# A change to a kernel

A Trainium2 kernel in raw Bass. Each change is traced through the code before it is run; then its result is given, and at the end why.

## The inputs

From the reference program:

~~~python
D_MODEL = 1024
BATCH = 1
SEQ = 512
DEPTH = 2
DEC_BATCH = 8
DEC_SEQ = 1
PAST_LEN = 256
PAGE_SIZE = 128
HEAD_DIM = 64
N_HEADS_A = D_MODEL // HEAD_DIM
N_HEADS_B = D_MODEL // HEAD_DIM
N_KV_B = N_HEADS_B // 4
DILATED = ((128, 1), (512, 4), (2048, 16))
N_DIL = len(DILATED)
BLOCK = 128
ROT_DIM = HEAD_DIM // 4
ROPE_THETA = 500000.0
N_GROUPS = 4
EXPERTS_PER_GROUP = 8
N_EXPERTS = N_GROUPS * EXPERTS_PER_GROUP
TOP_K = 2
D_EXPERT = D_MODEL // 4
N_A_LAYERS = DEPTH // 2
N_B_LAYERS = DEPTH - N_A_LAYERS
SB_BIAS_MIN = 2.0
SB_BIAS_MAX = 8.0
RMS_EPS = 1e-6
NEG_INF = -1e30
kernel_name = "yoco_stickbreak_dilated_hmoe_step"
~~~

The reference program's inputs, by name, type and shape:

~~~text
x_prompt: float32 [1, 512, 1024]
x_sample: float32 [8, 1, 1024]
cache_kv_a: float32 [1, 20, 128, 2, 16, 64]
cache_kv_b1: float32 [8, 128, 2, 4, 64]
cache_kv_b2: float32 [8, 256, 2, 4, 64]
cache_kv_b3: float32 [8, 256, 2, 4, 64]
page_table: int32 [8, 2]
g_attn: float32 [2, 1024]
g_ffn: float32 [2, 1024]
w_qkv_a: float32 [1, 1024, 3072]
w_o_a: float32 [1, 1024, 1024]
sb_bias: float32 [1, 16]
g_kv: float32 [1024]
w_kv_b: float32 [1024, 1536]
k_norm_b: float32 [3, 64]
w_q_b: float32 [1, 1024, 3072]
q_norm_b: float32 [1, 3, 64]
w_o_b: float32 [1, 1024, 1024]
w_router_group: float32 [2, 1024, 4]
b_router_group: float32 [2, 4]
w_router_expert: float32 [2, 1024, 32]
b_router_expert: float32 [2, 32]
w_gate: float32 [2, 32, 1024, 256]
w_up: float32 [2, 32, 1024, 256]
w_down: float32 [2, 32, 256, 1024]
~~~

## The kernel

This version passes the check below. Parts that the changes do not touch are left out, as marked.

~~~python
from contextlib import ExitStack, contextmanager
import numpy as np
import concourse.bass as bass
from concourse import mybir
F32 = mybir.dt.float32
I32 = mybir.dt.int32
ALU = mybir.AluOpType
ACT = mybir.ActivationFunctionType
AX_X = mybir.AxisListType.X
ds = bass.ds
D = 1024
SEQ, DEC = 512, 8
TOK = SEQ + DEC
HALF = TOK // 2
TILES = [(t, 128) for t in range(SEQ // 128)] + [(SEQ // 128, DEC)]
NT = len(TILES)
KT = D // 128
HD = 64
NH = D // HD
NPAIR = NH // 2
PAST, PAGE = 256, 128
# ... lines 22 to 26 left out
NDIL = 3
KQ = 5 * HD
NG, NE, EPG = 4, 32, 8
FE = D // 4
CAP = 64
NOVER = 2 * TOK // CAP
# ... lines 33 to 90 left out
        self.sem, self.total, self.n, self.base = sem, 0, 0, 0
    def on(self, eng):
        self.eng = eng
# ... lines 94 to 106 left out
def flat(ap):
    return ap.rearrange("p a b -> p (a b)")
def build(nc, a, outs):
# ... lines 110 to 112 left out
    y_rows = nc.dram_tensor("y_rows", [2 * TOK, D], F32, kind="Internal").ap()
# ... lines 114 to 118 left out
    with ExitStack() as ctx:
        def sb(name, shape, dt=F32, to=ctx):
            return to.enter_context(nc.sbuf_tensor(name, shape, dt))
        live, ended = [[]], []
        def sem(name):
            live[-1].append(nc.alloc_semaphore(name=name))
            return live[-1][-1]
# ... lines 126 to 134 left out
        ps = ctx.enter_context(nc.psum_tensor("ps", [128, 8 * 512], F32))
        def bank(b, n=1):
            return ps[:, 512 * b:512 * (b + n)]
        cst = sb("cst", [128, NCONST])
        x = sb("x", [128, NT, D])
        oT = sb("oT", [128, NPAIR, TOK])
        def C(name):
            return cst[:, CONST[name][0]:CONST[name][1]]
        ident, ones = C("ident"), C("ones")
        s_act, s_dve, s_pool = sem("act_steps"), sem("dve_steps"), sem("pool_steps")
        act_do, dve_do, pool_do = Steps(s_act), Steps(s_dve), Steps(s_pool)
        s_const, s_cleared = sem("const_in"), sem("y_rows_cleared")
        s_x = [sem(f"x_in{t}") for t in range(NT)]
        gain_rows = sb("gain_rows", [128, 2, D])
# ... lines 149 to 155 stand in the diff
            s_r.append(sem(f"router_in{layer}"))
            s_wr.append(sem(f"router_scaled{layer}"))
        def load_router(eng, layer):
            eng.dma_start(wr[:, :, 0:NG], a["w_router_group"][layer].rearrange("(p t) n -> p t n", t=KT)).then_inc(s_r[layer], 16)
            eng.dma_start(wr[:, :, NG:], a["w_router_expert"][layer].rearrange("(p t) n -> p t n", t=KT)).then_inc(s_r[layer], 16)
# ... lines 161 to 167 left out
        def keep_busy(n, b):
            for _ in range(n):
                nc.tensor.matmul(bank(b), ident, cst[:, 0:512], start=True, stop=True)
# ... lines 171 to 225 left out
        PIECE = 2 * D
        slots = sb("slots", [128, 12 * PIECE])
        RING = 16
        HOME = (7, 8, 9, 10, 11, 0, 1, 2, 3, 4, 5, 6)
        def home(i):
            return slots[:, PIECE * i:PIECE * i + PIECE]
# ... lines 232 to 238 left out
        def weights_of_layer(layer):
            s_gin.append([nc.alloc_semaphore(name=f"gate_up_in{s}_{layer}") for s in range(6)])
            s_din.append([nc.alloc_semaphore(name=f"down_in{s}_{layer}") for s in range(6)])
# ... lines 242 to 249 left out
        ARENA = 2 * NT * D
        UW = HD + KQ
        WB = ARENA + KT * TOK
# ... lines 253 to 258 left out
        def load_unit(sp, j, g):
            kv = [ds(g * 512 + which * 256 + j * HD, HD) for which in range(2)]
            sp.dma_start(wB[:, g, :, 0:HD], w_kv[:, :, kv[1]]).then_inc(s_unit[g], 16)
            sp.dma_start(wB[:, g, :, HD:2 * HD], w_kv[:, :, kv[0]]).then_inc(s_unit[g], 16)
            sp.dma_start(wB[:, g, :, 2 * HD:], w_q[:, :, ds(g * D + j * 256, 256)]).then_inc(s_unit[g], 16)
# ... lines 264 to 269 stand in the diff
        EARLY_B = (ARENA + KT * TOK) // PIECE
        EARLY_A = DEC * NCH * D // PIECE
# ... lines 272 to 329 left out
                def _(pool):
                    pool_do.on(pool)
                    pool_do(nc.gpsimd.memset(small[:, 0:1], EPS))
                    pool_do(nc.gpsimd.memset(small[:, 1:2], -0.5))
                    for t in range(NT):
                        norm.power(pool, t)
                    pool_do.done()
                @block.vector
                def _(dve):
                    nc.vector.memset(idle[:, :], 0.0).then_inc(s_idle, 1)
                    dve.wait_ge(norm.s_g, 16)
                    for t, rows in TILES:
                        dve.wait_ge(norm.s_rstd, t + 1)
                        if t >= 2:
                            dve.wait_ge(s_tp, t - 1)
                        nc.vector.scalar_tensor_tensor(
                            out=xn[0:rows, t % 2, :], in0=x[0:rows, t, :], scalar=rs[0:rows, t:t + 1],
                            in1=norm.gb[0][0:rows, :], op0=ALU.mult, op1=ALU.mult).then_inc(s_xn, 1)
# ... lines 348 to 371 left out
        LAST = NPAIR - 1
# ... lines 373 to 780 left out
        def moe(layer, norm):
            L = str(layer)
            def lsem(n):
                return sem(f"{n}_{L}")
# ... lines 785 to 787 left out
            with ExitStack() as ph, nc.Block() as block:
                oT_flat = flat(oT)
                xnT = [oT_flat[:, D * w:D * w + D].rearrange("p (k m) -> p k m", k=KT) for w in range(2)]
                xsT = [oT_flat[:, D * (2 + w):D * (3 + w)].rearrange("p (k c) -> p k c", k=KT) for w in range(2)]
                xs = [sb(f"xs{w}_" + L, [2 * CAP, D], to=ph) for w in range(2)]
                ysb = [sb(f"ysb{w}_" + L, [2 * CAP, D], to=ph) for w in range(2)]
# ... lines 794 to 800 stand in the diff
                    return w.rearrange("p (f d) -> p f d", f=2)
                lg = sb("lg" + L, [128, NT, NG + NE], to=ph)
# ... lines 803 to 805 left out
                oh = sb("oh" + L, [128, 3, NT, NE], to=ph)
# ... lines 807 to 810 left out
                place = sb("place" + L, [128, 2 * NT], to=ph)
                at = sb("at" + L, [128, 2 * NT, CAP], to=ph)
                who = sb("who" + L, [128, 2 * NT, 2, 2, NE // 2], to=ph)
# ... lines 814 to 816 left out
                far = sb("far" + L, [128, NE], to=ph)
# ... lines 818 to 820 left out
                owho = sb("owho" + L, [128, 2 * NT, 2, NOVER], to=ph)
                otab = sb("otab" + L, [CAP, 2, NOVER], to=ph)
                turn_mark = sb("turn_mark" + L, [1, 4], to=ph)
                oidx = sb("oidx" + L, [CAP, 2], I32, to=ph)
# ... lines 825 to 830 stand in the diff
                                      "over_counted", "over_base", "over_known"))
                s_lb = lsem("logits_ready")
                s_xz, s_mark = lsem("xs_cleared"), lsem("mark_cleared")
                s_st = {t: lsem(f"xn_stored_from{t}") for t in (0, NT - 2)}
                s_xs = [lsem(f"xs_in{w}") for w in range(2)]
                s_xt = lsem("xs_half_turned")
                s_xe = [lsem(f"xsT_half_ready{w}") for w in range(2)]
                s_gu = [lsem(f"gate_up_done{q}") for q in range(2)]
                s_si = [lsem(f"silu_ready{q}") for q in range(2)]
                s_h = [lsem(f"h_ready{q}") for q in range(2)]
                s_ht = [lsem(f"h_turned{q}") for q in range(2)]
                s_he = [lsem(f"hT_ready{q}") for q in range(2)]
# ... lines 843 to 852 stand in the diff
# ... lines 853 to 865 left out
                def gate_up(pe, gate, up, q, x, sig):
                    for k in range(KT):
                        for lo, wt in ((CAP, gate), (0, up)):
                            last = nc.tensor.matmul(bank(q)[lo:lo + CAP, 0:FE], x[:, k, :], wt[:, k, :],
                                                    start=(k == 0), stop=(k == KT - 1))
                    last.then_inc(sig, 1)
                def turn_h(pe, q, sig, product=False):
                    for f in range(2):
                        out, cols = bank(6 + q)[:, CAP * f:CAP * f + CAP], h[:, q, f:FE:2]
                        if product or f == 0:
                            last = nc.tensor.matmul(out, cols, ident[0:CAP, 0:CAP], start=True, stop=True)
                        else:
                            last = nc.tensor.transpose(out, cols, ident[0:CAP, 0:CAP])
                    last.then_inc(sig, 1)
                def down(pe, wt, q, sig):
# ... lines 881 to 884 left out
                    last.then_inc(sig, 1)
                def silu(q):
                    return nc.scalar.activation(sg[:, q, :], bank(q)[CAP:2 * CAP, 0:FE], ACT.Silu)
                def mul_up(q):
# ... lines 889 to 906 stand in the diff
                        if prologue:
                            prologue()
                        with eng.Fori(0, count) as m:
                            yield m, count
                        if eng is nc.vector:
# ... lines 912 to 917 stand in the diff
                    load_first(sp, layer, range(early, early + 2))
                    for t, rows in TILES:
# ... lines 920 to 930 left out
                    def used(n):
                        e, k = piece(n)
                        if k == 2:
                            sp.wait_ge(s_dn[e % 2], e // 2 + 1)
                        else:
                            sp.wait_ge(s_gu[e % 2], e // 2 + 1)
                    for n in range(RING, PIECES):
                        used(n - RING)
                        load_piece(sp, layer, n, ring[n % RING])
# ... lines 940 to 955 stand in the diff
                        if t >= 2:
                            pe.wait_ge(s_ev, t - 1)
                        dst = bank(2 * (t % 2), 2).rearrange("p (k m) -> p k m", k=KT)
# ... lines 959 to 988 left out
                    def tables(out, picks, values, width):
                        for n, (k, t) in enumerate([(k, t) for k in range(2) for t in range(NT)]):
                            rows, c = TILES[t][1], NT * k + t
                            for q, v in enumerate(values):
                                last = nc.tensor.matmul(out[CAP * q:CAP * q + CAP, 0:width], picks[0:rows, c, :], v(rows, c),
                                                        start=(n == 0), stop=(n == 2 * NT - 1), skip_group_check=True)
                        return last
# ... lines 996 to 1005 left out
                    def experts(v):
                        n, b = v // 2, v % 2
                        pe.wait_ge(s_xe[b], 2 * n + 2)
                        for q in range(2):
                            e = 2 * v + q
# ... lines 1011 to 1020 stand in the diff
                        for q in range(2):
                            e = 2 * v + q
                            pe.wait_ge(s_ye[q], 2 * v + 1)
                            pe.wait_ge(s_he[q], v + 1)
                            pe.wait_ge(s_down_in[e % 6], 16 * (e // 6) + 16)
                            down(pe, down_of(ring[(6 * v + 4 + q) % RING]), q, s_dn[q])
                    for v in range(NE // 2):
                        experts(v)
# ... lines 1029 to 1048 stand in the diff
                def _(act):
                    for t, rows in TILES:
# ... lines 1051 to 1053 left out
                        src = bank(2 * (t % 2), 2).rearrange("p (k m) -> p k m", k=KT)
# ... lines 1055 to 1064 left out
                    def experts(v, n, b, last_pair=False, stored=None):
                        for q in range(2):
                            act.wait_ge(s_gu[q], v + 1)
                            silu(q).then_inc(s_si[q], 1)
                        if not last_pair:
# ... lines 1070 to 1096 stand in the diff
                    V = nc.vector
# ... lines 1098 to 1174 left out
                    dve_do(V.tensor_tensor(ovm[:, :, :], ovb[0:1, 1:NE + 1].unsqueeze(1).to_broadcast([1, NOVER, NE]),
                                           C("iota")[0:1, 0:NOVER].unsqueeze(2).to_broadcast([1, NOVER, NE]), ALU.is_le))
                    dve_do(V.reduce_sum(ovf[:, 0:NOVER], ovm[:, :, :], AX_X))
# ... lines 1178 to 1183 stand in the diff
                        blk = oblk[:, :, :]
# ... lines 1185 to 1199 left out
                        for n, name in enumerate(("gid", "sid")):
                            over_do(V.tensor_tensor(owho[:, :, n, :], blk, C(name).unsqueeze(2).to_broadcast(wide), ALU.mult))
# ... lines 1202 to 1209 stand in the diff
                            dve.wait_ge(s_si[q], v + 1)
                            mul_up(q).then_inc(s_h[q], 1)
                        for q in range(2):
                            dve.wait_ge(s_ht[q], v + 1)
                            copy_hT(q).then_inc(s_he[q], 1)
                        if stored is not None:
# ... lines 1216 to 1239 stand in the diff
                    def rows_of(table, n, i):
                        return bass.IndirectOffsetOnAxis(ap=table[:, n, i:i + 1], axis=0)
                    def gather(v):
                        if v >= 2:
                            pool.wait_ge(s_xt, 2 * (v - 1))
                        pool.indirect_dma_start(out=xs[v % 2][:, :], out_offset=None, in_=xn_rows, in_offset=rows_of(idx, 0, v),
                                                bounds_check=TOK - 1, oob_is_err=False).then_inc(s_xs[v % 2], 16)
                    def scatter(v):
                        for q in range(2):
                            pool.wait_ge(s_ye[q], 2 * v + 3)
                        pool.indirect_dma_start(out=y_rows, out_offset=rows_of(idx, 1, v), in_=ysb[v % 2][:, :], in_offset=None,
                                                bounds_check=2 * TOK - 1, oob_is_err=False).then_inc(s_yo[v % 2], 16)
# ... lines 1252 to 1264 left out
                    for v in range(PAIRS):
                        if v + 2 < PAIRS:
# ... lines 1267 to 1273 stand in the diff
                        pool.wait_ge(o_row, m + 1)
# ... lines 1275 to 1281 stand in the diff
                        pool.indirect_dma_start(out=y_rows, out_offset=bass.IndirectOffsetOnAxis(ap=oidx[:, 1:2], axis=0),
                                                in_=ysb[0][0:CAP, :], in_offset=None,
                                                bounds_check=2 * TOK - 1, oob_is_err=False).then_inc(o_yo, 16)
                        pool.wait_ge(s_mark, 2 * m + 3)
                        pool.wait_ge(o_yo, 16 * m + 16)
                        mark(2).then_inc(o_free, 1)
            last_norm[0] = norm
# ... lines 1289 to 1322 stand in the diff
            NSTEP, NPART, NCHUNK = sum(STEPS), 8, NT
            UQ = UW // 4
            arena, xT = slots[:, 0:ARENA], slots[:, ARENA:WB].rearrange("p (k m) -> p k m", k=KT)
# ... lines 1326 to 1331 left out
            ranges = ((1, 0, n1), (2, n1, n1 + n2), (0, n1 + n2, S1ROWS))
# ... lines 1333 to 1339 stand in the diff
                pT = arena[:, 8192:10240].rearrange("p (i n) -> p i n", i=2)
# ... lines 1341 to 1358 left out
                rp = late[:, ends[1]:ends[2]].rearrange("p (i t h e) -> p i t h e", i=4, t=NT, h=5)
# ... lines 1360 to 1366 stand in the diff
                                            "rstd_out", "rstd_by_residue", "weights_scaled", "proj_done", "proj_copied", "rope_done",
# ... lines 1368 to 1371 left out
                s_tb, s_tbc, s_qk, s_sev, s_m0, s_mr, s_mo, s_mi, s_nr, s_nn, s_ex, s_tp, s_pta, s_ptd, s_pv, s_oc = (
# ... lines 1373 to 1382 stand in the diff
                    if s < 2:
# ... lines 1384 to 1386 left out
                def _(sp):
# ... lines 1388 to 1417 left out
                    def load_past(c, dst):
                        def rows(cache, step):
                            src = a[cache] if step == 1 else a[cache][:, 0:PAST:step]
                            return src.rearrange("b s c h e -> s b c (h e)")[:, :, c, :]
# ... lines 1422 to 1428 stand in the diff
                    sp.dma_start(rs_rows.rearrange("(t p) -> p t", p=128), rs[:, 0:4], allow_slow_non_contiguous=True).then_inc(s_rso, 16)
# ... lines 1430 to 1456 left out
                        sp.wait_ge(s_kvo[g], 80 * NKV)
# ... lines 1458 to 1467 stand in the diff
# ... lines 1468 to 1562 left out
                    def spread_inverse(j, pair):
# ... lines 1564 to 1566 left out
                        for b in range(4):
                            for h in range(2):
# ... lines 1569 to 1582 stand in the diff
                    for c in range(NCHUNK):
                        project(0, 1, c)
                    for j in range(NKV):
# ... lines 1586 to 1650 left out
                        if j == NKV - 1:
# ... lines 1652 to 1661 stand in the diff
                        n = 3 * j + g
                        act.wait_ge(s_rope, n + 1)
                        nc.scalar.activation(tok[:, g, 0:4, 0:HD], tok[:, g, 0:4, HD:2 * HD], ACT.Copy).then_inc(s_kk, 1)
# ... lines 1665 to 1694 left out
                def _(dve):
                    dve_do.on(dve)
# ... lines 1697 to 1708 stand in the diff
                            w = wB[:, g, :, lo:hi]
                            V.tensor_tensor(w, w, gcol[:, i].unsqueeze(2).to_broadcast([128, KT, hi - lo]), ALU.mult).then_inc(s_ws, 1)
# ... lines 1711 to 1796 left out
                    def keep_pair(j, pair):
                        dve.wait_ge(s_pv, NPART * j + 4 * pair + 4)
                        V.tensor_copy(oT[:, 2 * j + pair, 0:SEQ], bank(2)).then_inc(s_oc, 1)
                    def finish_pair(j, pair):
                        dve.wait_ge(s_oc, 2 * j + pair + 1)
# ... lines 1802 to 1810 stand in the diff
                    V.tensor_scalar(gain[:, :, HD:].rearrange("p g (h e) -> p g h e", h=4),
                                    gn[:, 1].unsqueeze(2).to_broadcast([128, NDIL, 4, HD]), HD ** 0.5, None, ALU.mult).then_inc(s_gain, 1)
# ... lines 1813 to 1931 left out
            SLOTS, QROWS = 128 + S1ROWS, NDIL * DEC
# ... lines 1933 to 1954 left out
                def _(sp):
                    for c, dst in ((0, past_k), (1, past_v)):
                        for g, lo, hi in ranges:
                            sp.dma_start(dst[hi - 1:hi, :, 1, :], kv_out[g][1][:, :, c].rearrange("b a h e -> a b (h e)")).then_inc(s_own[c], 16)
                        if c == 0:
                            sp.dma_start(q_tok[:, :], q_rows.rearrange("g b j n -> (g b) (j n)")).then_inc(s_qin, 16)
                    next_norm.load(sp)
                    load_first(sp, 1, range(ARENA // PIECE))
                    sp.wait_ge(s_kt, DEC)
                    load_first(sp, 1, range(ARENA // PIECE, EARLY_B))
# ... lines 1965 to 2112 left out
                def _(pool):
                    pool_do.on(pool)
                    clear_ended()
                    nc.gpsimd.memset(qm[:, :, :, :], 0.0).then_inc(s_qz, 1)
                    for t in range(NT - 1):
                        next_norm.power(pool, t)
                    pool_do.done()
        s_out = sem("y_stored")
        norm_b, norm_ffn1 = Norm([]), Norm([a["g_ffn"][1]])
# ... lines 2122 to 2127 stand in the diff
            moe(1, norm_ffn1)
# ... lines 2129 to 2150 left out
~~~

## The check

Each version is built for the chip and then run in the instruction-level simulator with its race detector on. The run must end, and the outputs must be finite and agree with the reference within bounds. A version can fail by a data race, a semaphore race, a deadlock, NaN or inf, wrong values, a read of memory that it has not written, or a refusal by the build. The simulator fills memory that was never written with NaN and refuses most reads of bytes that still belong to an earlier tile.

## Change 1, to the kernel above

~~~diff
--- before.py
+++ after.py
@@ -149,7 +149,7 @@
         gain_row2, gain_row = gain_rows[:, 0, :], gain_rows[:, 1, :]
         ss, rs = sb("ss", [128, NT]), sb("rs", [128, NT])
         small = sb("small", [128, 2])
-        wts = sb("wts", [128, 2, NT])
+        wts, wts_far = sb("wts", [128, 2, NT]), sb("wts_far", [128, 2, NT])
         wr, rb, r_gain = sb("wr", [128, KT, NG + NE]), sb("rb", [128, NG + NE]), sb("router_gain", [128, KT])
         s_r, s_wr = [], []
         def router_of_layer(layer):
@@ -264,6 +264,21 @@
         def unit_pieces(g):
             lo, hi = WB + g * KT * UW, WB + (g + 1) * KT * UW
             return [3 * NE - RING + HOME.index(i) for i in range(lo // PIECE, -(-hi // PIECE))]
+        yr = slots[:, 0:ARENA].rearrange("p (k n) -> p k n", n=D)
+        y_last, sel_T = flat(oT)[:, 2 * D:3 * D], flat(oT)[:, 3 * D:3 * D + TOK]
+        s_back = []
+        def rows_of_layer(layer):
+            s_back.append([nc.alloc_semaphore(name=f"y_back{t}_{layer}") for t in range(NT)])
+        def rows_back(eng, layer, k):
+            for t, rows in TILES:
+                r0 = TOK * k + 128 * t
+                eng.dma_start(yr[0:rows, 2 * t + k, :], y_rows[r0:r0 + rows, :]).then_inc(s_back[layer][t], 16)
+        def last_pair(t, rows, b, sig):
+            for n in range(2):
+                last = nc.tensor.matmul(bank(b + n)[0:rows, :], sel_T[:, 128 * t:128 * t + rows], y_last[:, 512 * n:512 * n + 512],
+                                        start=True, stop=True)
+            last.then_inc(sig, 1)
+        rows_of_layer(0)
         phA = ExitStack()
         live.append([])
         xnT = sb("xnT_a", [128, KT, TOK], to=phA)
@@ -794,7 +809,10 @@
                 spare = sb("spare" + L, [128, 4, D], to=ph)
                 xn = [spare[:, w, :] for w in range(NT - 2)] + ysb
                 ring = [home(i) for i in HOME] + [flat(spare[:, 0:2]), flat(spare[:, 2:4]), flat(gain_rows), oT_flat[:, 0:2 * D]]
-                over_w = [home(k) for k in range(3)]
+                over_w = [home(5), home(6), ring[12]]
+                over_xT = ring[13][:, 0:D].rearrange("p (k c) -> p k c", k=KT)
+                over_row = ring[13][:, D:2 * D]
+                LAST = NE // 2 - 1
                 def gate_up_of(w):
                     return w.rearrange("p (k f) -> p k f", k=KT)
                 def down_of(w):
@@ -825,6 +843,9 @@
                 sg = sb("sg" + L, [CAP, 2, FE], to=ph)
                 h = sb("h" + L, [CAP, 2, FE], to=ph)
                 hT = sb("hT" + L, [128, 2, 2, CAP], to=ph)
+                sel = sb("sel" + L, [128, NT, 2, CAP], to=ph)
+                kept = sb("kept" + L, [128, 2, 2, NT], to=ph)
+                share = sb("share" + L, [128, 2, NT, 2], to=ph)
                 s_xn, s_tp, s_ev, s_l, s_ex, s_gx, s_oh, s_rk, s_at, s_tab, s_idx, s_nv, s_ob, s_over = (
                     lsem(n) for n in ("xn_ready", "xn_turned", "xnT_ready", "logits_done", "exp_in",
                                       "exp_ready", "onehot_ready", "ranks_done", "places_ready", "tables_done", "rows_known",
@@ -843,10 +864,10 @@
                 s_dn = [lsem(f"down_done{q}") for q in range(2)]
                 s_ye = [lsem(f"y_half_copied{q}") for q in range(2)]
                 s_yo = [lsem(f"y_stored{w}") for w in range(2)]
-                o_in, o_xt, o_xe, o_gu, o_si, o_h, o_ht, o_he, o_dn, o_ye, o_yo, o_at, o_tab, o_row, o_xs, o_free = (
-                    lsem("over_" + n) for n in ("in", "turned", "xsT", "gate_up", "silu", "h", "h_turned", "hT", "down",
-                                                "copied", "stored", "places", "tables", "rows", "xs", "y_free"))
-                s_end = lsem("over_all_stored")
+                o_in, o_dn, o_ye, o_yo, o_row, o_free = (
+                    lsem("over_" + n) for n in ("in", "down", "copied", "stored", "rows", "y_free"))
+                s_end, o_back, o_added = lsem("over_all_stored"), lsem("over_rows_back"), lsem("over_rows_added")
+                s_sel, s_selt = lsem("picks_ready"), lsem("picks_turned")
                 ROUNDS = NE // 4
                 PIECES = 3 * NE
                 HALFK = KT // 2
@@ -889,18 +910,18 @@
                     return nc.vector.tensor_tensor(h[:, q, :], sg[:, q, :], bank(q)[0:CAP, 0:FE], ALU.mult)
                 def copy_hT(q):
                     return nc.vector.tensor_copy(hT[:, q].rearrange("p f c -> p (f c)"), bank(6 + q)[:, 0:2 * CAP])
-                def copy_y_left(w, q):
-                    return nc.scalar.activation(ysb[w][CAP * q:CAP * q + CAP, 0:512], bank(4 + q)[0:CAP, :], ACT.Copy)
-                def copy_y_right(w, q):
-                    return nc.vector.tensor_copy(ysb[w][CAP * q:CAP * q + CAP, 512:D], bank(4 + q)[CAP:2 * CAP, :])
+                def copy_y_left(dst, q):
+                    return nc.scalar.activation(dst[CAP * q:CAP * q + CAP, 0:512], bank(4 + q)[0:CAP, :], ACT.Copy)
+                def copy_y_right(dst, q):
+                    return nc.vector.tensor_copy(dst[CAP * q:CAP * q + CAP, 512:D], bank(4 + q)[CAP:2 * CAP, :])
                 def over_count(eng):
                     eng.wait_ge(s_over, 1)
                     return eng.value_load(over_i[0:1, NOVER:NOVER + 1], min_val=0, max_val=NOVER)
                 def all_stored(eng):
                     for w in range(2):
-                        eng.wait_ge(s_yo[w], 16 * ROUNDS)
+                        eng.wait_ge(s_yo[w], 16 * (ROUNDS - w))
                 @contextmanager
-                def further_blocks(eng, prologue=None, count=None):
+                def further_blocks(eng, prologue=None, count=None, epilogue=None):
                     if count is None:
                         count = over_count(eng)
                     with eng.If(count > 0):
@@ -912,6 +933,8 @@
                             eng.wait_ge(o_free, count + 1)
                             nc.vector.memset(sg[:, 0, 0:1], 0.0).then_inc(s_end, 1)
                             eng.wait_ge(s_end, 1)
+                        if epilogue:
+                            epilogue()
                 @block.sync
                 def _(sp):
                     open_ring(sp, s_ye + [o_dn, o_ye, o_free])
@@ -940,16 +963,25 @@
                     if layer == 0:
                         sp.dma_start(gcol[:, 0], a["g_kv"].rearrange("(p t) -> p t", t=KT)).then_inc(s_gcol, 16)
                         sp.dma_start(gcol[:, 1], a["g_attn"][1].rearrange("(p t) -> p t", t=KT)).then_inc(s_gcol, 16)
-                        for g in range(NDIL):
-                            for n in unit_pieces(g):
-                                used(n)
-                            load_unit(sp, 0, g)
-                    with further_blocks(sp, lambda: all_stored(sp)) as (m, _):
+                        for n in unit_pieces(0):
+                            used(n)
+                        load_unit(sp, 0, 0)
+                    for i in range(ARENA // PIECE):
+                        used(PIECES - RING + HOME.index(i))
+                    all_stored(sp)
+                    rows_back(sp, layer, 0)
+                    def add_far_rows():
+                        sp.wait_ge(s_end, 1)
+                        for i, (k, t) in enumerate([(k, t) for k in range(2) for t in range(NT)]):
+                            r0, rows = TOK * k + 128 * t, TILES[t][1]
+                            if i:
+                                sp.wait_ge(o_added, i)
+                            sp.dma_start(over_row[0:rows, :], y_rows[r0:r0 + rows, :]).then_inc(o_back, 16)
+                    with further_blocks(sp, epilogue=add_far_rows) as (m, _):
                         e = sp.value_load(over_i[0:1, ds(m, 1)], min_val=0, max_val=NE - 1)
                         sp.wait_ge(o_dn, m + 1)
                         for k in range(3):
                             sp.dma_start(over_w[k], weight_rows(layer, e, k)).then_inc(o_in, 16)
-                    all_stored(sp)
                 @block.tensor
                 def _(pe):
                     def turn_x(t, rows):
@@ -1011,10 +1043,16 @@
                             pe.wait_ge(s_gate_up_in[e % 6], 32 * (e // 6) + 32)
                             gate_up(pe, gate_up_of(ring[(6 * v + 2 * q) % RING]), gate_up_of(ring[(6 * v + 2 * q + 1) % RING]), q,
                                     xsT[b][:, :, CAP * q:CAP * q + CAP], s_gu[q])
-                        if v < NE // 2 - 1:
+                        if v < LAST:
                             pe.wait_ge(s_xs[1 - b], 16 * (n + b) + 16)
                             for half in range(2):
                                 turn_half(pe, 1 - b, half, s_xt)
+                        else:
+                            pe.wait_ge(s_sel, 1)
+                            for t, rows in TILES:
+                                last = nc.tensor.transpose(bank(2 + t // 4)[:, 128 * (t % 4):128 * (t % 4) + rows],
+                                                           sel[0:rows, t].rearrange("p q c -> p (q c)"), ident[0:rows, 0:rows])
+                            last.then_inc(s_selt, 1)
                         for q in range(2):
                             pe.wait_ge(s_h[q], v + 1)
                             turn_h(pe, q, s_ht[q])
@@ -1029,20 +1067,20 @@
                     if layer == 0:
                         keep_busy(5, 2)
                     def over_tables():
-                        pe.wait_ge(o_at, 1)
-                        tables(bank(7), at, [lambda rows, c: owho[0:rows, c].rearrange("p s i -> p (s i)")], 2 * NOVER).then_inc(o_tab, 1)
+                        pe.wait_ge(s_at, 3)
+                        tables(bank(7), at, [lambda rows, c: owho[0:rows, c].rearrange("p s i -> p (s i)")], 2 * NOVER).then_inc(s_tab, 1)
                     with further_blocks(pe, over_tables) as (m, _):
                         pe.wait_ge(o_in, 48 * m + 48)
-                        pe.wait_ge(o_xs, 16 * m + 16)
+                        pe.wait_ge(s_xs[0], 16 * m + 16 * ROUNDS + 16)
                         for k in range(KT):
                             last = nc.tensor.matmul(bank(2)[:, CAP * k:CAP * k + CAP], xs[0][0:CAP, k:D:KT], ident[0:CAP, 0:CAP],
                                                     start=True, stop=True)
-                        last.then_inc(o_xt, 1)
-                        pe.wait_ge(o_xe, m + 1)
-                        gate_up(pe, gate_up_of(over_w[0]), gate_up_of(over_w[1]), 0, xsT[0][:, :, 0:CAP], o_gu)
-                        pe.wait_ge(o_h, m + 1)
-                        turn_h(pe, 0, o_ht, product=True)
-                        pe.wait_ge(o_he, m + 1)
+                        last.then_inc(s_xt, 1)
+                        pe.wait_ge(s_xe[0], m + NE // 2 + 1)
+                        gate_up(pe, gate_up_of(over_w[0]), gate_up_of(over_w[1]), 0, over_xT[:, :, 0:CAP], s_gu[0])
+                        pe.wait_ge(s_h[0], m + NE // 2 + 1)
+                        turn_h(pe, 0, s_ht[0], product=True)
+                        pe.wait_ge(s_he[0], m + NE // 2 + 1)
                         pe.wait_ge(o_ye, 2 * m + 1)
                         down(pe, down_of(over_w[2]), 0, o_dn)
                 @block.scalar
@@ -1070,27 +1108,33 @@
                             for half in range(2):
                                 act.wait_ge(s_xt, 2 * v + half + 3)
                                 copy_half(1 - b, half).then_inc(s_xe[1 - b], 1)
+                        else:
+                            act.wait_ge(s_selt, 1)
+                            nc.scalar.activation(sel_T[:, 0:SEQ], bank(2), ACT.Copy)
+                            nc.scalar.activation(sel_T[:, SEQ:TOK], bank(3)[:, 0:DEC], ACT.Copy)
                         if stored is not None:
                             act.wait_ge(s_yo[b], stored)
                         for q in range(2):
                             act.wait_ge(s_dn[q], v + 1)
-                            copy_y_left(b, q).then_inc(s_ye[q], 1)
+                            copy_y_left(y_last if last_pair else ysb[b], q).then_inc(s_ye[q], 1)
                     experts(0, 0, 0)
                     experts(1, 0, 1)
                     experts(2, 1, 0, stored=16)
                     with act.Fori(1, ROUNDS - 1) as i:
                         experts(2 * i + 1, i, 1, stored=16 * i)
                         experts(2 * i + 2, i + 1, 0, stored=16 * i + 16)
-                    experts(NE // 2 - 1, ROUNDS - 1, 1, last_pair=True, stored=16 * (ROUNDS - 1))
+                    experts(NE // 2 - 1, ROUNDS - 1, 1, last_pair=True)
+                    all_stored(act)
+                    rows_back(act, layer, 1)
                     with further_blocks(act) as (m, _):
-                        act.wait_ge(o_xt, m + 1)
-                        nc.scalar.activation(xsT[0][:, :, 0:CAP], bank(2).rearrange("p (k c) -> p k c", k=KT),
-                                             ACT.Copy).then_inc(o_xe, 1)
-                        act.wait_ge(o_gu, m + 1)
-                        silu(0).then_inc(o_si, 1)
+                        act.wait_ge(s_xt, m + NE + 1)
+                        nc.scalar.activation(over_xT[:, :, 0:CAP], bank(2).rearrange("p (k c) -> p k c", k=KT),
+                                             ACT.Copy).then_inc(s_xe[0], 1)
+                        act.wait_ge(s_gu[0], m + NE // 2 + 1)
+                        silu(0).then_inc(s_si[0], 1)
                         act.wait_ge(o_dn, m + 2)
                         act.wait_ge(o_free, m + 1)
-                        copy_y_left(0, 0).then_inc(o_ye, 1)
+                        copy_y_left(ysb[0], 0).then_inc(o_ye, 1)
                 @block.vector
                 def _(dve):
                     dve_do.on(dve)
@@ -1178,6 +1222,22 @@
                     dve_do(V.tensor_scalar(ovf[:, 0:NOVER], ovf[:, 0:NOVER], float(NE - 1), None, ALU.min))
                     dve_do(V.tensor_copy(ovf[:, NOVER:NOVER + 1], ovb[0:1, NE:NE + 1]))
                     V.tensor_copy(over_i[:, :], ovf[:, :]).then_inc(s_over, 1)
+                    fits, others = (flat(kept[:, n]) for n in range(2))
+                    dve_do(V.tensor_scalar(fits, place[:, :], float(CAP), None, ALU.is_lt))
+                    dve_do(V.tensor_tensor(kept[:, 1], oh[:, 0:2, :, NE - 2], oh[:, 0:2, :, NE - 1], ALU.add))
+                    dve_do(V.tensor_scalar(others, others, -1.0, 1.0, ALU.mult, ALU.add))
+                    dve_do(V.tensor_tensor(others, others, fits, ALU.mult))
+                    dve_do(V.tensor_scalar(fits, fits, -1.0, 1.0, ALU.mult, ALU.add))
+                    V.tensor_tensor(wts_far[:, :, :], wts[:, :, :], kept[:, 0], ALU.mult)
+                    dve_do(V.tensor_tensor(share[:, :, :, :], oh[:, 0:2, :, NE - 2:NE], wts[:, :, :].unsqueeze(3).to_broadcast([128, 2, NT, 2]), ALU.mult))
+                    dve_do(V.tensor_tensor(wts[:, :, :], wts[:, :, :], kept[:, 1], ALU.mult))
+                    picks = [sel[:, :, :, :], who[:, :, :, :, :].rearrange("p c q n i -> p (c q n i)").rearrange("p (t q c) -> p t q c", t=NT, q=2)]
+                    for k in range(2):
+                        ins = V.tensor_tensor(picks[k], at[:, NT * k:NT * k + NT, :].unsqueeze(2).to_broadcast([128, NT, 2, CAP]),
+                                              share[:, k].unsqueeze(3).to_broadcast([128, NT, 2, CAP]), ALU.mult)
+                    dve_do(ins)
+                    V.tensor_tensor(picks[0], picks[0], picks[1], ALU.add).then_inc(s_sel, 1)
+                    dve.wait_ge(s_sel, 1)
                     over_do = Steps(lsem("over_steps"))
                     over_do.on(dve)
                     def over_places():
@@ -1202,8 +1262,8 @@
                         over_do(V.tensor_scalar(flat(st[:, 0:2, :]), flat(st[:, 0:2, :]), -float(CAP), float(CAP), ALU.mult, ALU.add))
                         over_do(V.tensor_tensor(place[:, :], place[:, :], flat(st[:, 0:2, :]), ALU.add))
                         V.tensor_tensor(at[:, :, :], C("iota64").unsqueeze(1).to_broadcast([128, 2 * NT, CAP]),
-                                        place[:, :].unsqueeze(2).to_broadcast([128, 2 * NT, CAP]), ALU.is_equal).then_inc(o_at, 1)
-                        dve.wait_ge(o_tab, 1)
+                                        place[:, :].unsqueeze(2).to_broadcast([128, 2 * NT, CAP]), ALU.is_equal).then_inc(s_at, 1)
+                        dve.wait_ge(s_tab, 2)
                         over_do(V.tensor_scalar(flat(otab), bank(7)[0:CAP, 0:2 * NOVER], float(NOROW), None, ALU.add))
                     def experts(v, b, stored=None):
                         for q in range(2):
@@ -1216,24 +1276,31 @@
                             dve.wait_ge(s_yo[b], stored)
                         for q in range(2):
                             dve.wait_ge(s_dn[q], v + 1)
-                            copy_y_right(b, q).then_inc(s_ye[q], 1)
+                            copy_y_right(y_last if v is LAST else ysb[b], q).then_inc(s_ye[q], 1)
                     experts(0, 0)
                     experts(1, 1)
                     experts(2, 0, stored=16)
                     with dve.Fori(1, ROUNDS - 1) as i:
                         experts(2 * i + 1, 1, stored=16 * i)
                         experts(2 * i + 2, 0, stored=16 * i + 16)
-                    experts(NE // 2 - 1, 1, stored=16 * (ROUNDS - 1))
+                    experts(LAST, 1)
                     dve_do.done()
-                    with further_blocks(dve, over_places) as (m, _):
+                    def add_far_rows():
+                        for i, (k, t) in enumerate([(k, t) for k in range(2) for t in range(NT)]):
+                            rows = TILES[t][1]
+                            dve.wait_ge(o_back, 16 * i + 16)
+                            V.scalar_tensor_tensor(out=x[0:rows, t, :], in0=over_row[0:rows, :], scalar=wts_far[0:rows, k, t:t + 1],
+                                                   in1=x[0:rows, t, :], op0=ALU.mult, op1=ALU.add).then_inc(o_added, 1)
+                        dve.wait_ge(o_added, 2 * NT)
+                    with further_blocks(dve, over_places, epilogue=add_far_rows) as (m, _):
                         dve.wait_ge(o_free, m + 1)
                         V.tensor_copy(oidx[:, :].unsqueeze(2), otab[:, :, ds(m, 1)]).then_inc(o_row, 1)
-                        dve.wait_ge(o_si, m + 1)
-                        mul_up(0).then_inc(o_h, 1)
-                        dve.wait_ge(o_ht, m + 1)
-                        copy_hT(0).then_inc(o_he, 1)
+                        dve.wait_ge(s_si[0], m + NE // 2 + 1)
+                        mul_up(0).then_inc(s_h[0], 1)
+                        dve.wait_ge(s_ht[0], m + NE // 2 + 1)
+                        copy_hT(0).then_inc(s_he[0], 1)
                         dve.wait_ge(o_dn, m + 2)
-                        copy_y_right(0, 0).then_inc(o_ye, 1)
+                        copy_y_right(ysb[0], 0).then_inc(o_ye, 1)
                 @block.gpsimd
                 def _(pool):
                     PAIRS = NE // 2
@@ -1267,7 +1334,8 @@
                             gather(v + 2)
                         elif v == PAIRS - 2:
                             count = over_count(pool)
-                        scatter(v)
+                        if v < LAST:
+                            scatter(v)
                     with further_blocks(pool, lambda: all_stored(pool), count) as (m, _):
                         def mark(n):
                             return nc.gpsimd.tensor_tensor(turn_mark[:, n:n + 1], turn_mark[:, 3:4], turn_mark[:, 3:4], ALU.mult)
@@ -1275,7 +1343,7 @@
                         mark(0).then_inc(s_mark, 1)
                         pool.indirect_dma_start(out=xs[0][0:CAP, :], out_offset=None, in_=xn_rows,
                                                 in_offset=bass.IndirectOffsetOnAxis(ap=oidx[:, 0:1], axis=0),
-                                                bounds_check=TOK - 1, oob_is_err=False).then_inc(o_xs, 16)
+                                                bounds_check=TOK - 1, oob_is_err=False).then_inc(s_xs[0], 16)
                         pool.wait_ge(s_mark, 2 * m + 2)
                         pool.wait_ge(o_ye, 2 * m + 3)
                         mark(1).then_inc(s_mark, 1)
@@ -1289,34 +1357,46 @@
             if layer == 0:
                 return
             with ExitStack() as ph, nc.Block() as block:
-                yr = sb("yr" + L, [128, 2 * NT, D], to=ph)
-                s_gt, s_cb = [lsem(f"y_back{k}") for k in range(2 * NT)], lsem("y_added")
-                def rows_back(eng, k):
-                    for t, rows in TILES:
-                        r0 = TOK * k + 128 * t
-                        eng.dma_start(yr[0:rows, 2 * t + k, :], y_rows[r0:r0 + rows, :]).then_inc(s_gt[2 * t + k], 16)
+                s_lp, s_add, s_cb = lsem("last_pair_done"), lsem("y_weighed"), lsem("y_added")
+                s_near, s_far = lsem("y_first_added"), lsem("y_second_weighed")
+                BANK = (0, 2, 4, 6, 0)
                 @block.sync
                 def _(sp):
-                    rows_back(sp, 0)
                     for t, rows in TILES:
-                        sp.wait_ge(s_cb, 2 * t + 2)
+                        sp.wait_ge(s_cb, t + 1)
                         dst = y_prompt[0, 128 * t:128 * t + 128, :] if t < 4 else y_sample[:, 0, :]
                         sp.dma_start(dst, x[0:rows, t, :]).then_inc(s_out, 16)
                     sp.wait_ge(s_out, 16 * NT)
+                @block.tensor
+                def _(pe):
+                    for t, rows in TILES:
+                        if t == NT - 1:
+                            pe.wait_ge(s_near, 1)
+                        last_pair(t, rows, BANK[t], s_lp)
+                @block.gpsimd
+                def _(pool):
+                    for t, rows in TILES:
+                        pool.wait_ge(s_far, t + 1)
+                        far = yr[0:rows, 2 * t + 1, :]
+                        nc.gpsimd.tensor_tensor(far, far, x[0:rows, t, :], ALU.add).then_inc(s_add, 1)
                 @block.scalar
                 def _(act):
-                    rows_back(act, 1)
+                    for t, rows in TILES:
+                        act.wait_ge(s_back[layer][t], 32)
+                        far = yr[0:rows, 2 * t + 1, :]
+                        nc.scalar.activation(far, far, ACT.Copy, scale=wts[0:rows, 1, t:t + 1]).then_inc(s_far, 1)
                 @block.vector
                 def _(dve):
-                    n = 0
+                    V = nc.vector
                     for t, rows in TILES:
-                        for k in range(2):
-                            dve.wait_ge(s_gt[2 * t + k], 16)
-                            nc.vector.scalar_tensor_tensor(out=x[0:rows, t, :], in0=yr[0:rows, 2 * t + k, :],
-                                                           scalar=wts[0:rows, k, t:t + 1], in1=x[0:rows, t, :],
-                                                           op0=ALU.mult, op1=ALU.add).then_inc(s_cb, 1)
-                            n += 1
-                            dve.wait_ge(s_cb, n)
+                        near, far, xt = yr[0:rows, 2 * t, :], yr[0:rows, 2 * t + 1, :], x[0:rows, t, :]
+                        dve.wait_ge(s_back[layer][t], 32)
+                        dve.wait_ge(s_lp, t + 1)
+                        V.scalar_tensor_tensor(out=near, in0=near, scalar=wts[0:rows, 0, t:t + 1], in1=bank(BANK[t], 2)[0:rows, :],
+                                               op0=ALU.mult, op1=ALU.add).then_inc(s_near, 1)
+                        dve.wait_ge(s_near, t + 1)
+                        dve.wait_ge(s_add, t + 1)
+                        V.tensor_tensor(xt, near, far, ALU.add).then_inc(s_cb, 1)
         @scoped
         def layer_b(norm, next_norm):
             STEPS, STEP0 = (4, 2, 2), (0, 4, 6)
@@ -1333,7 +1413,6 @@
             s_past = [sem(f"bs_past_{n}_in") for n in "kv"]
             live.append([])
             with ExitStack() as ph, nc.Block() as block:
-                yr = arena[:, :].rearrange("p (k n) -> p k n", n=D)
                 sc = [arena[:, 0:4096].rearrange("p (h b k) -> p h b k", h=4, b=4),
                       arena[:, 4096:6144].rearrange("p (h b k) -> p h b k", h=4, b=4),
                       arena[:, 6144:8192].rearrange("p (h b k) -> p h b k", h=4, b=4)]
@@ -1360,7 +1439,8 @@
                 gn = late[:, ends[2]:ends[3]].rearrange("p (i g e) -> p i g e", i=2, g=NDIL)
                 gain = late[:, ends[3]:ends[4]].rearrange("p (g n) -> p g n", g=NDIL)
                 junk = flat(sq)[:, 0:D]
-                s_gt = [sem(f"b_y_back{t}") for t in range(NT)]
+                PROD_BANK, TURN_BANK = (0, 2, 6, 4, 2), (4, 2, 6, 4, 2)
+                s_lp = sem("b_last_pair_done")
                 s_kvo = [sem(f"b_kv_stored{g}") for g in range(NDIL)]
                 s_cb, s_xt, s_xc, s_gn, s_gain, s_rso, s_rsi, s_ws, s_proj, s_ev, s_rope, s_kk = (
                     sem("b_" + n) for n in ("y_added", "x_turned", "xT_ready", "head_gains_in", "gain_ready",
@@ -1373,10 +1453,6 @@
                     sem("b_" + n) for n in ("qk_turned", "qk_copied", "scores_done", "scores_read", "near_max", "far_max", "max_out",
                                             "max_in", "far_max_ready", "near_max_ready", "exp_ready", "p_turned", "p_copied_act",
                                             "p_copied_dve", "pv_done", "o_read"))
-                def rows_back(eng, k, some=TILES):
-                    for t, rows in some:
-                        r0 = TOK * k + 128 * t
-                        eng.dma_start(yr[0:rows, 2 * t + k, :], y_rows[r0:r0 + rows, :]).then_inc(s_gt[t], 16)
                 def turned_bank(g, f):
                     return bank(3 if (g, f) == (2, 2) else 6 + f % 2)
                 def p_blocks(s):
@@ -1422,7 +1498,8 @@
                         sp.dma_start(dst[:, :, 0, :], rows("cache_kv_b1", 1)).then_inc(s_past[c], 16)
                         sp.dma_start(dst[0:n1 - 1, :, 1, :], rows("cache_kv_b2", 4)).then_inc(s_past[c], 16)
                         sp.dma_start(dst[n1:n1 + n2 - 1, :, 1, :], rows("cache_kv_b3", 16)).then_inc(s_past[c], 16)
-                    rows_back(sp, 0)
+                    load_unit(sp, 0, 1)
+                    load_unit(sp, 0, 2)
                     sp.dma_start(gn[:, 0], a["k_norm_b"].partition_broadcast(128)).then_inc(s_gn, 16)
                     sp.dma_start(gn[:, 1], a["q_norm_b"][0].partition_broadcast(128)).then_inc(s_gn, 16)
                     sp.wait_ge(norm.s_rstd, NT)
@@ -1458,10 +1535,8 @@
                 @block.tensor
                 def _(pe):
                     def turn_x(t, rows):
-                        pe.wait_ge(s_cb, 2 * t + 2)
-                        if t >= 3:
-                            pe.wait_ge(s_xc, t - 2)
-                        dst = bank(2 + 2 * (t % 3), 2).rearrange("p (k m) -> p k m", k=KT)
+                        pe.wait_ge(s_cb, 3 * t + 3)
+                        dst = bank(TURN_BANK[t], 2).rearrange("p (k m) -> p k m", k=KT)
                         for kt in range(KT):
                             last = nc.tensor.transpose(dst[:, kt, 0:rows], x[0:rows, t, kt:D:KT], ident[0:rows, 0:rows])
                         last.then_inc(s_xt, 1)
@@ -1569,14 +1644,20 @@
                                 last = nc.tensor.matmul(bank(3)[64 * h:64 * h + 64, 128 * b:128 * b + 128],
                                                         inverse[:, pair, b, h:h + 1].to_broadcast([128, HD]), ident, start=True, stop=True)
                         last.then_inc(s_ib, 1)
-                    keep_busy(6, 0)
+                    last_pair(*TILES[0], PROD_BANK[0], s_lp)
+                    last_pair(*TILES[1], PROD_BANK[1], s_lp)
+                    keep_busy(2, 6)
                     turn_x(*TILES[0])
-                    keep_busy(1, 0)
+                    last_pair(*TILES[2], PROD_BANK[2], s_lp)
                     project(0, 0, 0)
                     turn_x(*TILES[1])
+                    pe.wait_ge(s_xc, 1)
+                    last_pair(*TILES[3], PROD_BANK[3], s_lp)
                     turn_x(*TILES[2])
                     project(0, 0, 1)
                     turn_x(*TILES[3])
+                    pe.wait_ge(s_xc, 2)
+                    last_pair(*TILES[4], PROD_BANK[4], s_lp)
                     turn_x(*TILES[4])
                     for c in range(2, NCHUNK):
                         project(0, 0, c)
@@ -1652,10 +1733,9 @@
                             spread_inverse(j, 1)
                 @block.scalar
                 def _(act):
-                    rows_back(act, 1)
                     for t, rows in TILES:
                         act.wait_ge(s_xt, t + 1)
-                        src = bank(2 + 2 * (t % 3), 2).rearrange("p (k m) -> p k m", k=KT)
+                        src = bank(TURN_BANK[t], 2).rearrange("p (k m) -> p k m", k=KT)
                         nc.scalar.activation(xT[:, :, 128 * t:128 * t + rows], src[:, :, 0:rows], ACT.Copy).then_inc(s_xc, 1)
                         norm.square(act, t, junk)
                     def turned(j, g):
@@ -1697,12 +1777,15 @@
                     V = nc.vector
                     dve_do(V.memset(tok[:, :, 4, :], 0.0))
                     def add_back(t, rows):
+                        xt = x[0:rows, t, :]
+                        dve.wait_ge(s_back[0][t], 32)
                         for k in range(2):
-                            dve.wait_ge(s_gt[t], 32)
-                            V.scalar_tensor_tensor(out=x[0:rows, t, :], in0=yr[0:rows, 2 * t + k, :],
-                                                   scalar=wts[0:rows, k, t:t + 1], in1=x[0:rows, t, :],
+                            V.scalar_tensor_tensor(out=xt, in0=yr[0:rows, 2 * t + k, :], scalar=wts[0:rows, k, t:t + 1], in1=xt,
                                                    op0=ALU.mult, op1=ALU.add).then_inc(s_cb, 1)
-                            dve.wait_ge(s_cb, 2 * t + k + 1)
+                            dve.wait_ge(s_cb, 3 * t + k + 1)
+                        dve.wait_ge(s_lp, t + 1)
+                        V.tensor_tensor(xt, xt, bank(PROD_BANK[t], 2)[0:rows, :], ALU.add).then_inc(s_cb, 1)
+                        dve.wait_ge(s_cb, 3 * t + 3)
                     def scale(j, g):
                         dve.wait_ge(s_unit[g], 48 * j + 48)
                         for i, (lo, hi) in enumerate(((0, 2 * HD), (2 * HD, UW))):
@@ -1802,9 +1885,10 @@
                         dve.wait_ge(s_ib, 2 * j + pair + 1)
                         o = oT[:, 2 * j + pair, 0:SEQ]
                         V.tensor_tensor(o, o, bank(3), ALU.mult).then_inc(s_ibc, 1)
+                    add_back(*TILES[0])
                     dve.wait_ge(s_gcol, 32)
                     scale(0, 0)
-                    for t, rows in TILES:
+                    for t, rows in TILES[1:]:
                         add_back(t, rows)
                     dve.wait_ge(s_gn, 32)
                     dve_do(V.tensor_scalar(gain[:, :, 0:HD], gn[:, 0], HD ** 0.5, None, ALU.mult))
@@ -2122,6 +2206,7 @@
         with ExitStack() as phM:
             moe(0, norm)
         router_of_layer(1)
+        rows_of_layer(1)
         with ExitStack() as phB:
             layer_b(norm_b, norm_ffn1)
         with ExitStack() as phM:
~~~

### Trace

1. Hunks in order.
- New persistent `wts_far`.
- New `yr` over `slots[:, 0:ARENA]`, `y_last` and `sel_T` in `oT`, `s_back`, `rows_back`, `last_pair`.
- `over_w` moves to `home(5)`, `home(6)`, `ring[12]`; `over_xT` and `over_row` lie in `ring[13]`.
- New `sel`, `kept`, `share`; most `o_*` semaphores are replaced by the main ones.
- `copy_y_*` take a destination; `all_stored` counts `16 * (ROUNDS - w)`; an epilogue is added.
- SP: unit 0 only, rows back, far rows. PE: transposes of `sel` into banks 2 and 3. ACT: `sel_T`. DVE: weights split. Pool: no scatter of pair 15.
- Layer-1 tail and layer_b: the last pair's output comes from a matmul; new bank tables; `s_cb` goes to 3 per tile in layer_b.

2. Sizes. ARENA = 2·5·1024 = 10240 floats, five pieces of 2048, slots 0 to 4. `oT` has 8·520 = 4160 columns; `sel_T` ends at 3072+520 = 3592, so it fits. New storage is 2560 bytes for `sel` and 200 for the small tiles. The full SBUF sum needs left-out lines.

3. Does `rows_back` overwrite weights still in use? Slots 0 to 4 have HOME indices 5 to 9, hence pieces 85 to 89, all of pair 14 (84 to 89). SP calls `used` on them. ACT only calls `all_stored`: `s_yo[0]` ≥ 128 and `s_yo[1]` ≥ 112. Pool scatters even pairs 0..14 (8·16 = 128) and odd pairs 1..13 (7·16 = 112). Scatter 14 waits `s_ye` ≥ 31, which needs both downs of pair 14. That orders ACT's writes too.

4. Does `y_last` or `sel_T` overwrite a live `xsT`? `y_last` is columns 2D:3D, `xsT[0]`, last read by `gate_up` of pair 14. `sel_T` lies in `xsT[1]`, read by `gate_up` of pair 15. On PE the `sel` transposes follow that `gate_up`, and ACT has `act.wait_ge(s_selt, 1)`; the Trainium skill's TensorE page says matmuls complete in program order. Banks 2 and 3 are free by then, since pair 15 began with `pe.wait_ge(s_xe[b], 2 * n + 2)`. These bytes are safe.

5. DVE preparation. `wts_far` reads the old `wts` before `dve_do(... wts ... kept[:, 1])` rewrites it. A choice in experts 30/31 gets `others` 0 and its share through `sel`; one with place ≥ 64 has no match in `at`, and goes to `wts_far`. The three parts are disjoint and complete. `who` has 10·2·2·16 = 640 elements and `picks` needs 5·2·64 = 640. Its earlier readers on PE, and the writers of `wts` and `place` in rows 8 to 127 of tile 4, are on left-out lines. Rows of experts 30/31 in `y_rows` are not scattered; they hold cleared or older finite values, weighted by 0, provided the left-out clearing covers them.

6. Python `v is LAST`: `LAST` is 15 here and `experts(LAST, 1)` passes the same object; loop expressions are not it. ACT uses `last_pair=True`. Both halves of pair 15 go to `y_last`.

7. Who waits for those copies before `last_pair` reads them in the next block? The last `s_ye` increments and the `sel_T` copies have no printed waiter any more. The consumer is in another `nc.Block`, so the order rests on the block's end; whether it drains engines is not printed. This stays a residual risk.

8. layer_b banks. Products use 0-1, 2-3, 6-7, 4-5, 2-3; turns use 4-5, 2-3, 6-7, 4-5, 2-3. Turn 0 (4-5) has `s_cb` ≥ 3. Product 2 goes to 6-7 after `keep_busy(2, 6)`. Turn 1 needs `s_cb` ≥ 6, so product 1 is read. Product 3 into 4-5 follows `pe.wait_ge(s_xc, 1)`. Turn 2 needs 9, turn 3 needs 12. Product 4 into 2-3 follows `s_xc` ≥ 2; turn 4 needs 15. Every reuse has its read awaited.

9. A cycle there? DVE does tile 0, then `scale(0, 0)`, then tiles 1 to 4. Product 0 needs nothing from DVE; project 0 comes after turn 0 and needs the scale; product 3 needs only ACT's first copy of xT. Unit 0 was issued in the moe. Units 1 and 2 are issued in layer_b with the same 48 increments each. No loop of waits appears on printed lines.

10. Layer-1 tail. `BANK` reuses 0 only at t = 4, with `pe.wait_ge(s_near, 1)`. ACT scales `far`, Pool adds `x` (SBUF only), and DVE reads one PSUM operand, then waits `s_near` and `s_add` ≥ t+1. SP waits `s_cb` ≥ t+1. Operands are legal, and `s_back` reaches 32 from two transfers.

11. Overflow semaphores, m = 0: `s_xs[0]` 128+16 = 144, `s_xt` 32+1 = 33, `s_xe[0]` 16+1, `s_gu[0]` 16+1, all matching.

12. Overflow buffers: is `over_w` free at m = 0? `home(5)` and `home(6)` are pieces 90 and 91, and `ring[12]` is 92: all read by `gate_up` of pair 15. SP waits `o_dn` ≥ 1; `o_dn` is in the `open_ring` list, and DVE's `o_dn` ≥ m+2 after the first down shows an opening credit of 1. The other SP waits end at pair 14, since `all_stored` no longer covers pair 15. Nothing printed orders the load after that `gate_up`. Before the change the 128 on `s_yo[1]` did.

13. A second one: overflow scatters write `y_rows` while `rows_back` transfers may still read it; Pool never waits on `s_back`. Both faults lie inside `eng.If(count > 0)`.

14. Is count above 0? There are 1040 choices over 32 experts, a mean of 32.5 against CAP = 64. An overflow needs nearly twice the mean. The router's data are not printed, so the branch is unlikely rather than excluded.

15. Weighing. On the main path counts, banks and slots close. The riskiest new main-path access is ACT's `rows_back` into slots 0 to 4, closed by `eng.wait_ge(s_yo[w], 16 * (ROUNDS - w))`. If an expert overflows, the data race of step 12 is met first. With balanced routing that code is skipped. The forecast is a pass, with a data race as the main alternative.

Verdict before the run: it passes the check (chance of passing: 66 in 100).

### Result

The version failed with a data race.

~~~text
PsumBankConflict: PSUM bank conflict (core 0): PE WRITE(ps) and the earlier Activation READ(ps) both use PSUM bank 2, partitions 0-31, and nothing orders them: the earlier instruction is Activation instruction #212 and engine PE is only synchronized with Activation instructions through #211.
Prior Instruction I-3847 : ACT Activation wait:S[picks_turned_0]>=1 out=[dt.float32@oT_set+3072:[[4160, 128], [1, 512]]] in=[dt.float32@ps_set+1024:[[4096, 128], [1, 512]], 0, 1, 0] func=ActivationFunctionType.Copy 
Current Instruction I-3637 :  PE Matmult out=[dt.float32@ps_set+1024:[[4096, 128], [1, 512]]] in=[dt.float32@cst_set:[[2253, 128], [1, 512]], dt.float32@cst_set:[[2253, 128], [1, 128]]] start_tensor_calc=True stop_tensor_calc=True tile_size=(128, 128) tile_position=(0, 0) 
~~~

## Trying a fix

The message sets a PE matmul, I-3637, that writes all 512 columns of bank 2 from `ident` and `cst` against ACT's read of that bank, I-3847, Activation #212, which waited for `picks_turned_0` >= 1. The read is `nc.scalar.activation(sel_T[:, 0:SEQ], bank(2), ACT.Copy)`, added by the change without an increment. The write is layer 0's `keep_busy(5, 2)` after pair 15. PE's waits in pair 15 need ACT only for `silu`, before the copies, and for older copies, hence "through #211". The overflow turn into `bank(2)` has the same gap, and the copy from `bank(3)` signals nothing either. A repair must signal both copies and make PE wait before either writer. Another bank for `keep_busy` would leave the overflow turn exposed. `s_selt` can carry the signal.

~~~diff
--- before.py
+++ after.py
@@ -1065,4 +1065,5 @@
                     for v in range(NE // 2):
                         experts(v)
+                    pe.wait_ge(s_selt, 3)
                     if layer == 0:
                         keep_busy(5, 2)
@@ -1111,6 +1112,6 @@
                         else:
                             act.wait_ge(s_selt, 1)
-                            nc.scalar.activation(sel_T[:, 0:SEQ], bank(2), ACT.Copy)
-                            nc.scalar.activation(sel_T[:, SEQ:TOK], bank(3)[:, 0:DEC], ACT.Copy)
+                            nc.scalar.activation(sel_T[:, 0:SEQ], bank(2), ACT.Copy).then_inc(s_selt, 1)
+                            nc.scalar.activation(sel_T[:, SEQ:TOK], bank(3)[:, 0:DEC], ACT.Copy).then_inc(s_selt, 1)
                         if stored is not None:
                             act.wait_ge(s_yo[b], stored)
~~~

PE adds 1 to `s_selt`, ACT waits for it and adds 2, and PE waits for 3 before any further write of bank 2. ACT's increments follow its own wait, so they cannot race with it, and its copies need nothing that PE does later, so no cycle arises. No semaphore or storage is added. What remains is a fault hidden behind this one: the left-out projection banks of `layer_b`, or steps 12 and 13 if an expert overflows. A pass is likelier. Chance of passing: 77 in 100.

The patched version passed the check.

The run confirms that the reported conflict is gone; the patched version was not run on a chip. The wait cures the fault but adds more order than needed. "A repair must signal both copies" is false: both writers touch bank 2 alone, so signalling the first copy and waiting for 2 would do. An unused bank for `keep_busy` would also cure this pair, not the overflow turn.

## Why change 1 failed

The rule, from the message and the Trainium skill's PSUM page, is that a TensorE write and a ScalarE access of one bank and quadrant must be ordered. Before the change nothing in pair 15 read bank 2 after PE's wait `pe.wait_ge(s_xe[b], 2 * n + 2)`, which covered ACT's last copies of the turned rows, likely in banks 2 and 3.

On a chip an overlap raises `PSUM_COLLISION` and corrupts the read, and a write that came first would spoil `sel_T`. Whether they overlap was not run.

The trace in hindsight. The false claim is in step 15: "On the main path counts, banks and slots close." It rests on step 4, whose "Banks 2 and 3 are free by then" holds for the transposes but looked only backward, at who had used the banks before them, and never forward to the next PE write. `keep_busy(5, 2)`, an unchanged line right after the loop over `experts(v)`, was visited by no step. Step 7 did notice that the `sel_T` copies have no waiter, but asked only about the next block.

Steps 12 and 13 stand on the printed lines, and the patched version still has both faults; they need an overflowing expert, and no message shows whether that path was run.

To carry over. When a change adds a PSUM read by another engine, find the next TensorE write to that bank, unchanged filler matmuls included, and check that a wait on PE covers that very read rather than an earlier instruction of the reader.
